# A change to a kernel

A Trainium2 kernel in raw Bass. Each change is traced through the code before it is run; then its result is given, and at the end why.

## The inputs

From the reference program:

~~~python
D_MODEL = 1024
BATCH = 1
SEQ = 256
DEPTH = 2
N_EVEN = (DEPTH + 1) // 2
N_ODD = DEPTH // 2
EPS = 1e-6
GDN_HEADS = D_MODEL // 256
GDN_DK = 128
GDN_DV = 128
GDN_CONV = 4
GDN_CHUNK = 64
SB_HEADS = D_MODEL // 128
SB_DH = 64
SB_BLOCK = 128
RET_HEADS = D_MODEL // 256
RET_DK = 256
RET_DV = 512
RET_CHUNK = 128
ROPE_BASE = 10000.0
FFN_HIDDEN = ((8 * D_MODEL // 3 + 255) // 256) * 256
GDN_QK = GDN_HEADS * GDN_DK
GDN_VW = GDN_HEADS * GDN_DV
SB_W = SB_HEADS * SB_DH
HYB_SPLITS = (GDN_QK, GDN_QK, GDN_VW, GDN_VW, GDN_HEADS, GDN_HEADS, SB_W, SB_W, SB_W)
HYB_IN = sum(HYB_SPLITS)
CONV_CH = 2 * GDN_QK + GDN_VW
MIX_W = GDN_VW + SB_W
RET_QK = RET_HEADS * RET_DK
RET_VW = RET_HEADS * RET_DV
RET_SPLITS = (RET_QK, RET_QK, RET_VW, RET_VW)
RET_IN = sum(RET_SPLITS)
MIX_WIDTH = D_MODEL
LRU_WIDTH = MIX_WIDTH // 2
LRU_BLOCKS = 8
LRU_BLOCK_DIM = LRU_WIDTH // LRU_BLOCKS
CONV_WIDTH = 4
LRU_C = 8.0
N_HEADS = 8
HEAD_DIM = (MIX_WIDTH - LRU_WIDTH) // N_HEADS
def setup_inputs(seed=0):
    out = dict(first_inputs(seed))
    for name, value in second_inputs(seed + 1).items():
        if name != "x":
            out[name + "_2"] = value
    return out
def setup_inputs(seed=0):
    import zlib
    import numpy as np
    out = dict(_drawn_inputs(seed))
    spreads = {}
    factors = {'sb_q_norm': 4.908,
     'sb_k_norm': 5.047,
     'lru_ba_2': 24.877,
     'lru_bx_2': 8.0,
     'cmp_pos_k_2': 33.556,
     'cmpk_b1_2': 50.342,
     'cmpk_b2_2': 64.0,
     'cmp_pos_v_2': 4.536,
     'cmpv_b1_2': 6.725,
     'cmpv_b2_2': 4.46,
     'gn_lru_g_2': 5.456,
     'gn_nsa_g_2': 5.116}
    for name, (base, spread) in spreads.items():
        noise = np.random.default_rng([zlib.crc32(name.encode()), seed]).standard_normal(out[name].shape)
        drawn = base * np.exp(spread * noise) if base else spread * noise
        out[name] = __import__('jax').numpy.asarray(drawn.astype(out[name].dtype))
    for name, factor in factors.items():
        out[name] = (out[name] * factor).astype(out[name].dtype)
    return out
~~~

## The kernel

This version passes the check below. Parts that the changes do not touch are left out, as marked.

~~~python
from contextlib import ExitStack
import numpy as np
import concourse.bass as bass
from concourse import mybir
F32 = mybir.dt.float32
F32R = mybir.dt.float32r
U32 = mybir.dt.uint32
ALU = mybir.AluOpType
AF = mybir.ActivationFunctionType
AX = mybir.AxisListType
P = 128
T = 256
# ... lines 13 to 20 left out
NRAW = 4
# ... lines 22 to 25 left out
UNIT = 1024
# ... lines 27 to 50 left out
class Signal:
    def __init__(self, handle):
        self.handle, self.value, self.at, self.known = handle, 0, {}, False
    def up(self, name=None):
        self.value += 1
        if name is not None:
            self.mark(name)
        return self.handle, 1
    def mark(self, name):
        if self.known:
            assert self.at[name] == self.value, (name, self.at[name], self.value)
        self.at[name] = self.value
    def __getitem__(self, name):
        return self.handle, self.at[name] if self.known else 1
    @property
    def now(self):
        assert self.value > 0
        return self.handle, self.value
class Trio:
    def __init__(self, name, make):
        self.pe, self.act, self.dve = (Signal(make(f"{name}_{e}")) for e in ("pe", "act", "dve"))
class Quiet:
    def then_inc(self, *a):
        return self
# ... lines 75 to 79 left out
class Weave:
    def __init__(self):
        self.live = []
    def add(self, strand):
        self.live.append(strand)
    def run(self, steps):
        for _ in range(steps):
            if not self.live:
                return
            g = self.live.pop(0)
            try:
                next(g)
                self.live.append(g)
            except StopIteration:
                pass
# ... lines 95 to 98 left out
    def finish(self):
        while self.live:
            self.run(1)
def in_turn(*strands):
    strands = list(strands)
    while strands:
        for g in list(strands):
            try:
                next(g)
# ... lines 108 to 114 left out
class Room:
# ... lines 116 to 127 left out
    def mark(self):
        return [s[0] for s in self.spans]
# ... lines 130 to 138 left out
def program(nc, dr, out):
    ctx = ExitStack()
    def sem(name):
        return ctx.enter_context(nc.semaphore(name))
# ... lines 143 to 165 left out
    keepm, keepr = place("keep", 1024), place("keep_r", 1024, F32R, o_keep)
    o_oh = at[0]
    ohm, ohr0 = place("oh", 1024), place("oh_r0", 1024, F32R, o_oh)
    rawm = place("raw", NRAW * UNIT)
# ... lines 170 to 175 left out
    raws = [rawm[:, i * UNIT:(i + 1) * UNIT] for i in range(NRAW)]
    ident, ones, iota, tri = (cst0[:, quarter(i)] for i in range(4))
    cact, epsc, lneps = small_v[:, 132:140], small_v[:, 140:141], small_v[:, 141:142]
    gmat = gmem.rearrange("p (t e) -> p t e", t=T)
    def bank(i, k=1):
        return PS[:, i, :] if k == 1 else PS[:, i:i + k, :]
    def top(i):
        return gmem[:, 32768 - 1024 * (i + 1):32768 - 1024 * i]
    def col(name, i=0, n=1):
        a = COL[name][0] + i
        return cols[:, a:a + n]
    def row(name, a=0, n=None):
        o, k = ROW[name]
        n = k if n is None else n
        return dr["rows"][o + a:o + a + n].partition_broadcast(P)
    def const(name, n=None):
        o, k = CST[name]
        return dr["cst"][:, o:o + (n or k)]
    units, scaled, plain, whole = [], {}, set(), set()
    BACK = list(range(NEXP - 4, NEXP)) + list(range(NEXP - 4))
    FIRST = [(m, q) for m in (2, 0, 3, 1) for q in range(4)]
# ... lines 197 to 212 stand in the diff
    units += [(dr["hyb_out"][k], UNIT) for k in HYB_OUT]
    ffn_out = [dr["ffn_out"][l].rearrange("(k p) n -> k p n", p=P) for l in range(2)]
    units += [(dr["ffn_in"][0][m], UNIT) for m in range(2 * FM)] + [(ffn_out[0][k], UNIT) for k in range(FM)]
    units += [(dr["ret_qk"][i], UNIT) for i in range(16)]
    units += [(dr["ret_a"][n][i], UNIT) for n in range(8) for i in range(4)]
    ret_out = dr["ret_w_out"][0].rearrange("(k p) n -> k p n", p=P)
    units += [(ret_out[k], UNIT) for k in range(16)]
    units += [(dr["ffn_in"][1][m], UNIT) for m in range(2 * FM)] + [(ffn_out[1][k], UNIT) for k in range(FM)]
    for l in range(2):
        units += [(dr["w_in2c"][l, i], UNIT) for i in MIX_COLS[0:8]]
        units += [(dr["w_in2a"][l][i][:, 0:280 * n], 280 * n) for i, n in enumerate((3, 3, 2))]
        whole.update(range(len(units) + 2, len(units) + 5))
        units += [(dr["w_in2c"][l, i], UNIT) for i in MIX_COLS[8:16]]
        w_out2 = dr["w_out2"][l].rearrange("(k p) n -> k p n", p=P)
        for n in range(2):
            for i in range(2):
                scaled[len(units)] = [(512 * k, 512 * k + 512, col(f"gnl{l}", 2 * i + k)) for k in range(2)]
                units.append((dr["w_out2a"][l, n, i], UNIT))
        for k in range(4, 8):
            scaled[len(units)] = [(0, UNIT, col(f"gnn{l}", k - 4))]
            units.append((w_out2[k], UNIT))
        units += [(dr["wq"][l, i], UNIT) for i in range(16)]
        units += [(dr["uv"][l][e, :, 0:1024], UNIT) for e in range(NEXP)]
        units += [(dr["uv"][l][e, :, 1024:2048], UNIT) for e in BACK]
    NU = len(units)
# ... lines 238 to 244 stand in the diff
        return wr[:, k, 0, 0:n], wr[:, k, 1, 0:n]
    class Ahead:
        def __init__(self):
            self.unit, self.next = -1, 0
        def step(self):
            self.unit += 1
        def to_split(self, step=1):
            self.unit += step
# ... lines 253 to 259 stand in the diff
    N = Trio("norm", sem)
    C = Trio("conv", sem)
    G = Trio("gdn", sem)
    K = Trio("stick", sem)
    A = Trio("ada", sem)
    R = Trio("ret", sem)
    S = Trio("nsa", sem)
    L = Trio("lru", sem)
    Q = Trio("route", sem)
    Z = Trio("spread", sem)
    trios = [W, X, N, C, G, K, A, R, S, L, Q, Z]
    raw_in = [sem(f"raw_in{i}") for i in range(NRAW)]
    aux_in = [sem(f"aux_in{i}") for i in range(NAUX)]
# ... lines 273 to 278 stand in the diff
    zeroed, kin_made = Signal(sem("zeroed")), Signal(sem("kin_made"))
    spilled = [sem(f"spilled{i}") for i in range(8)]
    back_in = [sem(f"back_in{i}") for i in range(8)]
    out_sem = sem("out_sem")
    M = Room(gmem, [(0, 32768 - 4096)])
    con = M.get(11 * 128, (11, 128))
    maskneg, sbmask, negtri, negones = (con[:, i, :] for i in range(4))
    alog, dtb, gdnn, sbq, sbk = M.get(4), M.get(4), M.get(128), M.get(64), M.get(64)
    gabw = M.get(64, (8, 8))
    hy_h = M.get(2048, (2, 1024))
    oab = hy_h
    qkv = [M.get(1024, (4, 256)) for _ in range(3)]
    gate = M.get(1024, (2, 512))
# ... lines 292 to 298 stand in the diff
    M.back(m1)
    sk_qT, sk_kT = M.get(1024, (4, 256)), M.get(1024, (4, 256))
    sk_aT = M.get(3072, (8, 384))
    sk_ta, sk_sp = (v.rearrange("p a n -> p (a n)")[:, 0:768].rearrange("p (h t) -> p h t", h=2) for v in sqkv[0:2])
    gfour = [M.get(512, (4, 128)) for _ in range(23)]
    gsq = gfour[0:4]
    ktok, vb, vnew = gfour[4:6], gfour[6:8], gfour[8:10]
    ET, LT, AT = gfour[0:2], gfour[10:12], gfour[12:14]
    NT, Dm, DT = gfour[14:16], gfour[16:18], gfour[18:20]
    qd, wT, S1 = gfour[20], gfour[21], gfour[22]
    kbe, kdec = gfour[2], gfour[3]
    Xm = ET
    gb = M.get(8 * 9)
    g_, beta, gcs, gtot, eg, ekd, be = (gb[:, 8 * i:8 * i + 8] for i in range(7))
    g3, beta3, gc3, ekd3, be3 = (v.rearrange("p (a h) -> p a h", a=2) for v in (g_, beta, gcs, ekd, be))
    nf0 = ohm
    hy_tmp = gmem[:, 0:2048].rearrange("p (a n) -> p a n", a=2)
    M = Room(gmem, [(2 * FM * 256, 32768 - 10240)])
    ff_aux = M.get(NAUX * UNIT, (NAUX, UNIT))
# ... lines 318 to 324 left out
    re_aux = M.get(NAUX * UNIT, (NAUX, UNIT))
# ... lines 326 to 334 left out
    rob = [v[:, 512 * i:512 * i + 512] for v in (keepm, ohm, crf, rcon) for i in range(2)]
# ... lines 336 to 381 left out
    keep = keepm.rearrange("p (j t) -> p j t", j=4)
# ... lines 383 to 419 left out
    for e in range(NEXP):
# ... lines 421 to 423 left out
        PACE.append(n)
        done_ += n
    def order(s):
        bg = Weave()
        s["prologue"]()
        s["first_sums"]()
        for i, (m, q) in enumerate(FIRST):
            s["modulate"](m, q)
            if i == 11:
                s["first_norm"](0)
        s["first_norm"](1)
        for p in range(6):
            for i in range(2):
                s["qkv"](p, i)
                bg.run(3)
            if p % 2:
                bg.add(s["conv"](p // 2))
        for i in range(4):
            s["gate_rows"](i)
            bg.run(3)
            if i in (1, 2):
# ... lines 445 to 459 stand in the diff
                bg.add(stick)
        for i, (m, q) in enumerate(THIRD):
            s["modulate"](m, q)
            if i % 2:
                bg.run(6)
            if i == 11:
                s["add_up"](ADDED[0])
        bg.until_done(stick)
        s["hybrid_turn"](1)
        s["add_up"](ADDED[1])
        for k in HYB_OUT[0:4]:
            s["hybrid_out"](k)
            bg.run(4)
        bg.finish()
        s["hybrid_turn"](0)
        for k in HYB_OUT[4:8]:
            s["hybrid_out"](k)
        for l in range(2):
            s["ada_norm"](("ffn", l))
            if l == 0:
                bg.add(s["mods"](0))
            for m in range(FM):
                for i in range(2):
                    s["ffn_in"](l, m, i)
                bg.run(1)
            for k in range(FM):
                s["ffn_out"](l, k)
                bg.run(1)
            bg.finish()
            if l == 0:
                retention(s, bg)
        for l in range(2):
# ... lines 492 to 494 left out
            for p in range(8):
                for i in range(2):
                    s["peer_q"](l, p, i)
                    bg.run(1)
                if p == 0:
                    bg.add(routing(s, l))
            for e in range(NEXP):
                s["peer_u"](l, e)
                bg.run(PACE[e])
            bg.finish()
# ... lines 505 to 569 left out
    def retention(s, bg):
# ... lines 571 to 575 left out
        bg.add(scores)
        bg.add(s["mods"](1))
        for n in range(4):
            for i in range(4):
                s["ret_v"](n, i)
                bg.run(2)
        bg.until_done(scores)
        products = s["ret_products"]()
        for u in range(16):
            s["ret_g"](u // 4, u % 4)
            if u < 8:
                next(products)
                next(products)
            elif u == 8:
                s["ret_root"]()
            elif u < 15:
# ... lines 592 to 594 left out
            bg.run(1)
        bg.until_done(products)
        s["ret_scale"](6)
        s["ret_scale"](7)
        for k in range(16):
            s["ret_out"](k)
            if k < 2:
                s["ret_turn"](6 + k)
            if k == 8:
                bg.finish()
    def routing(s, l):
        yield from s["scan"](l)
        yield from s["router"](l, 0)
        yield from in_turn(s["spread"](l, 0), s["router"](l, 1))
        yield from s["spread"](l, 1)
    turn_banks = {("ffn", 0): (4, 6), "ret": (2, 4), ("ffn", 1): (4, 6), ("l1", 0): (6, 0), ("l1", 1): (6, 0), ("l2", 0): (4, 6)}
    def bias_of_norm(tag):
        late = xr.rearrange("p s k t -> p (s k t)")[:, 3072:4096]
        return late if tag[0] == "l2" else keepr
    def turn_bank(tag, a, g):
        return turn_banks[tag][a] + g
    norms = {"hyb": (hy_h, hy_sh, hy_aa), ("ffn", 0): (ff_h, top(1), top(2)), "ret": (re_h, top(4), top(5)),
             ("ffn", 1): (ff_h, top(7), top(8))}
    mod_rows = [(hy_sh, 0), (hy_aa, 1)] + [(top(i), 2 + i) for i in range(4)]
    def mod_dst(m):
        return mod_rows[m // 2][0][:, 512 * (m % 2):512 * (m % 2) + 512]
    def mod_bank(m):
        return FIRST.index((m, 0)) // 4 % 2 if m < 4 else m % 2
    MODS = [(0, 10), (0, 11)] + [(1, m) for m in range(12)]
    MOD_PARTS = [range(8), range(8, 14)]
    def ada_dst(n):
        return top(3 + n // 2)[:, 512 * (n % 2):512 * (n % 2) + 512]
    def is_scale(n):
        return n // 2 in (2, 5)
    def tensor_program(pe):
        n_unit = [0]
        drained = {}
        def claim(*banks):
            for b in banks:
                if b in drained:
                    pe.wait_ge(*drained.pop(b))
        def mm(o, pairs, first=True, final=True, skip=False):
            for i, (a, b) in enumerate(pairs):
                ins = pe.matmul(o, a, b, start=first and i == 0, stop=final and i == len(pairs) - 1,
                                skip_group_check=skip)
            return ins
        def mm3(o, triples, first=True, final=True, skip=False):
            pairs = []
# ... lines 643 to 649 left out
        def next_unit():
            j = n_unit[0]
            n_unit[0] += 1
            pe.wait_ge(*W.dve[j])
            return (j, *halves_of(j))
        fresh = []
        def col_unit(o, src):
            j, hi, lo = next_unit()
            hi, lo = (v.rearrange("p (k n) -> p k n", k=KD) for v in (hi, lo))
            if fresh:
                early_unit(hi, lo, src, o, o).then_inc(*W.pe.up(j))
                return
            mm3(o, [(hi[:, k, :], lo[:, k, :], src[:, 0, k, :], src[:, 1, k, :])
                    for k in range(KD)]).then_inc(*W.pe.up(j))
# ... lines 664 to 673 left out
        def wide_unit(b, src):
# ... lines 675 to 677 left out
            if fresh:
                early_unit(hi, lo, src, both_[:, 0, :], both_[:, 1, :]).then_inc(*W.pe.up(j))
# ... lines 680 to 683 left out
            ins.then_inc(*W.pe.up(j))
        def row_unit(banks, src, i, of, n, kn, ku):
# ... lines 686 to 692 left out
            ins.then_inc(*W.pe.up(j))
        def out_unit(b, src, k, k0, of):
            j, hi, lo = next_unit()
            if fresh:
# ... lines 697 to 708 left out
                ins.then_inc(*W.pe.up(j))
# ... lines 710 to 715 left out
            ins.then_inc(*W.pe.up(j))
        def out_last(b, c_of, ks, sig, ready=None):
            held = [next_unit() for _ in ks]
            for a in range(2):
                for n in range(2):
                    e = slice(512 * n, 512 * n + 512)
                    for k, (j, hi, lo) in zip(ks, held):
# ... lines 723 to 725 left out
                        ins = mm3(bank(b + 2 * a + n), [(ch[:, quarter(a)], cl[:, quarter(a)], hi[:, e], lo[:, e])],
                                  False, k == ks[-1], True)
                        if (a, n) == (1, 1):
                            ins.then_inc(*W.pe.up(j))
                    if (a, n) != (1, 1):
                        ins.then_inc(*X.pe.up(("half", sig, a, n)))
        def rows_of(src):
            return lambda k: (src[:, 0, k, :], src[:, 1, k, :])
        def turn4(b, src, t0, sig):
            for j in range(4):
                ins = pe.transpose(bank(b)[:, quarter(j)], src[:, t0 + 128 * j:t0 + 128 * j + 128], ident)
            ins.then_inc(*sig)
        def prologue():
            pe.wait_ge(*X.act["cact"])
        def first_sums():
            pass
        def modulate(m, q):
# ... lines 743 to 749 stand in the diff
            pe.wait_ge(raw_in[j % NRAW], 16 * (j // NRAW + 1))
            mm(bank(b), [(bc(cact[:, 2 * q + k:2 * q + k + 1], [P, P]), raws[j % NRAW][:, k * 512:(k + 1) * 512])
                         for k in range(2)], q == 0, q == 3, True).then_inc(*W.pe.up(j))
            if q == 3:
                drained[b] = X.dve["mod", m]
# ... lines 755 to 761 stand in the diff
            pass
        def first_norm(g):
            if g == 0:
                pe.wait_ge(start_in, 16)
            else:
                busy(3, 2)
            for a in range(2):
                pe.wait_ge(*N.dve["hyb", "h", a, g])
                b = 4 + 2 * a + g
                claim(b)
                turn4(b, hy_h[:, a, :], 512 * g, N.pe.up(("hyb", "t", a, g)))
                drained[b] = N.dve["hyb", "lo", a, g]
            if g:
                fresh.append("hyb")
        def norm_turn(tag, src, diag):
            bias = bias_of_norm(tag)
            pe.wait_ge(*N.dve[tag, "bias"])
# ... lines 779 to 793 left out
        def ada_norm(tag):
            norm_turn(tag, norms[tag][0], mod_diag)
            fresh.append(tag)
# ... lines 797 to 830 left out
        def gdn():
# ... lines 832 to 845 left out
            for a in range(2):
                for c, src in enumerate((k_, v_)):
# ... lines 848 to 954 left out
        def stick():
            sq, sk, sv_ = sqkv
            yield
            for c, src in enumerate((sq, sk)):
# ... lines 959 to 966 left out
            for g0 in range(0, 8, 2):
# ... lines 968 to 979 left out
                pe.wait_ge(*K.dve["sp", g0])
# ... lines 981 to 990 left out
            for a in range(2):
                claim(2 + a)
                for hh in range(8):
                    e = slice(64 * hh, 64 * hh + 64)
                    pairs = [(sk_aT[:, hh, quarter(a)], sv_[:, 0, e])]
                    if a:
                        pairs.append((sk_aT[:, hh, 256:384], sv_[:, 1, e]))
# ... lines 998 to 1001 left out
        def hybrid_turn(g):
# ... lines 1003 to 1008 left out
            fresh.append("hyo")
        def hybrid_out(k):
# ... lines 1011 to 1014 left out
            elif k == 1:
# ... lines 1016 to 1036 left out
        def ffn_out_(l, k):
# ... lines 1038 to 1044 left out
            elif k == FM - 3:
# ... lines 1046 to 1072 left out
        def ret_products():
            pe.wait_ge(*R.dve["AT", 3])
            pe.wait_ge(*X.act["rv", 3, 1])
            for hh in range(4):
                for a in range(2):
# ... lines 1078 to 1081 left out
                    if a:
                        pairs.append((rAT[:, hh, 256:384], rv[:, 1, e]))
# ... lines 1084 to 1105 left out
        def ret_out_(k):
# ... lines 1107 to 1112 left out
            elif k == 13:
# ... lines 1114 to 1116 left out
        def mix_start(l):
            if l == 0:
# ... lines 1119 to 1125 left out
                fresh.append("x2")
            else:
                fresh.append(("l2", 0))
# ... lines 1129 to 1142 left out
        def cmp_hidden(l):
            claim(7)
            pe.wait_ge(cmp_in[l], 64)
            pe.wait_ge(*kin_made[l])
# ... lines 1147 to 1198 left out
        def att_scores(l, st):
# ... lines 1200 to 1203 left out
            pe.wait_ge(*zeroed[l, "kz"])
# ... lines 1205 to 1256 left out
        def early_half(l, a, units_):
# ... lines 1258 to 1264 left out
            for k, j, hi, lo in units_:
# ... lines 1266 to 1268 left out
                if a == 0:
                    ins.then_inc(*W.pe.up(j))
        def first_half(l, a, units_):
            for k, j, hi, lo in units_:
# ... lines 1273 to 1276 left out
                if a == 0:
                    ins.then_inc(*W.pe.up(j))
# ... lines 1279 to 1282 left out
        def mix_out(l, k):
# ... lines 1284 to 1287 left out
            elif k == 6:
# ... lines 1289 to 1294 left out
        def peer_start(l):
            fresh.append(("l1", l))
# ... lines 1297 to 1351 left out
        def peer_v(l, e):
# ... lines 1353 to 1359 left out
            if e == 0:
# ... lines 1361 to 1371 left out
                ins.then_inc(*W.pe.up(j))
# ... lines 1373 to 1379 left out
            ins.then_inc(*W.pe.up(j))
# ... lines 1381 to 1383 left out
        order({"prologue": prologue, "first_sums": first_sums, "first_norm": first_norm, "modulate": modulate, "ada_norm": ada_norm, "qkv": qkv_, "conv": conv,
               "gate_rows": gate_rows, "gab_rows": gab_rows, "stick_rows": stick_rows, "gdn": gdn, "stick_q": stick_q, "stick": stick, "add_up": add_up,
# ... lines 1386 to 1397 left out
    def scalar_program(act):
# ... lines 1399 to 1401 left out
        def split(step=1):
            for j in ahead.to_split(step):
# ... lines 1404 to 1406 left out
                act.wait_ge(raw_in[j % NRAW], 16 * (j // NRAW + 1))
                if k >= NSPLIT:
                    act.wait_ge(*W.pe[halved[k - NSPLIT]])
                hi = halves_of(j)[0]
                *first, (a, b, c) = parts_of(j)
                for a_, b_, c_ in first:
                    f(hi[:, a_:b_], raws[j % NRAW][:, a_:b_], AF.Identity, scale=c_)
                if c is None:
                    f(hi[:, a:b], raws[j % NRAW][:, a:b], AF.Copy).then_inc(*W.act.up(j))
                else:
                    f(hi[:, a:b], raws[j % NRAW][:, a:b], AF.Identity, scale=c).then_inc(*W.act.up(j))
        def done():
            return W.pe[ahead.unit]
# ... lines 1420 to 1422 left out
        def inverse_root(T_, name, v):
            act.wait_ge(*T_.dve[name, "var"])
            f(v, v, AF.Ln).then_inc(*T_.act.up())
            act.wait_ge(*T_.act.now)
# ... lines 1427 to 1438 left out
        def prologue():
            act.wait_ge(col_in, 16)
            f(cact, col("c", 0, 8), AF.Silu).then_inc(*X.act.up("cact"))
# ... lines 1442 to 1452 left out
        def row_scale(tag, v, bias, scale, diag, a):
            f(v, v, AF.Ln, scale=scale, bias=bias).then_inc(*N.act.up())
            act.wait_ge(*N.act.now)
            f(v, v, AF.Exp, scale=-0.5).then_inc(*N.act.up((tag, "root", a)))
            if diag:
                act.wait_ge(*N.act.now)
# ... lines 1459 to 1464 left out
        def modulate(m, q):
            split()
        def ada_norm(tag):
            name = {("ffn", 0): ("hyb out",), "ret": ("ffn out", 0), ("ffn", 1): ("ret out",)}[tag]
            used = {("ffn", 0): hy_tmp, "ret": ff_h, ("ffn", 1): re_tmp}[tag]
            for a in range(2):
                part = small_v[:, 4 + a:5 + a]
                for n in range(2):
                    i, e = 2 * a + n, slice(512 * n, 512 * n + 512)
                    act.wait_ge(*X.dve[(*name, i)])
                    f(used[:, a, e], x[:, a, e], AF.Square,
                      accum_out=small_v[:, i:i + 1]).then_inc(*N.act.up((tag, "sq", i)))
                    act.wait_ge(*N.act.now)
# ... lines 1478 to 1512 left out
        def gdn():
# ... lines 1514 to 1527 left out
            for i in range(4):
# ... lines 1529 to 1531 left out
                act.wait_ge(*G.act.now)
# ... lines 1533 to 1587 left out
        def add_up(m):
            pass
        def stick():
# ... lines 1591 to 1597 left out
            for c, dst in enumerate((sk_qT, sk_kT)):
# ... lines 1599 to 1601 left out
            for g0 in range(0, 8, 2):
                z = PS[:, 2:4, 0:384]
                act.wait_ge(*K.pe["z", g0])
                if g0:
                    act.wait_ge(*K.dve["sp", g0 - 2])
                f(sk_ta, z, AF.Abs).then_inc(*K.act.up())
                act.wait_ge(*K.act.now)
                f(sk_ta, sk_ta, AF.Exp, scale=-1.0).then_inc(*K.act.up())
                act.wait_ge(*K.act.now)
# ... lines 1611 to 1730 left out
        def mix_col(l, i):
# ... lines 1732 to 1740 left out
            for j in range(i - 3 if i == 15 else i - 1, i + 1):
# ... lines 1742 to 1746 left out
                elif c < 8:
                    f(gl[:, c - 4, :], src, AF.Gelu_apprx_tanh, bias=bias).then_inc(*X.act.up(("col", l, j)))
                elif c < 12:
                    f(nqT[:, c - 8, :], src, AF.Identity, bias=qb8[:, 4 * l + c - 8:4 * l + c - 7],
                      scale=0.125).then_inc(*X.act.up(("col", l, j)))
                elif c in (12, 15):
# ... lines 1753 to 1762 left out
        def cmp_hidden(l):
            act.wait_ge(*S.pe["h", l])
            for i in range(2):
# ... lines 1766 to 1769 left out
                else:
                    act.wait_ge(*zeroed[l, "hv"])
                    f(hv4[:, :, :, 0:15], bc(h.unsqueeze(2), [64, 2, 4, 15]), AF.Gelu_apprx_tanh,
                      bias=col(f"b1v{l}")[r]).then_inc(*S.act.up(("h", l, 1)))
        def cmp_out(l):
            act.wait_ge(*S.pe["kv", l])
            act.wait_ge(*zeroed[l, "kc"])
# ... lines 1777 to 1781 left out
        def lru_decay(l):
            for j, (dst, bias) in enumerate(((ra, "ba"), (ri, "bx"))):
# ... lines 1784 to 1850 left out
        def mix_out(l, k):
            if k == 4:
                split()
            elif k < 7:
# ... lines 1855 to 1889 left out
        def spread(l, a):
            act.wait_ge(*Q.dve["keep", l, a])
            for i in range(34):
                if i < 32:
# ... lines 1894 to 1896 left out
                    elif a:
# ... lines 1898 to 1901 left out
                    act.wait_ge(*Z.act.now)
# ... lines 1903 to 1918 left out
        def peer_u(l, e):
# ... lines 1920 to 1928 left out
            late.append(e)
# ... lines 1930 to 1933 left out
        def halve(l, e):
            act.wait_ge(*X.dve["w", l, e])
            if e >= 3:
                act.wait_ge(*W.pe[base_v[l] + e - 3])
# ... lines 1938 to 1951 left out
        order({"prologue": prologue, "first_sums": first_sums, "first_norm": first_norm, "modulate": modulate, "ada_norm": ada_norm, "qkv": qkv_, "conv": conv,
               "gate_rows": gate_rows, "gab_rows": gab_rows, "stick_rows": stick_rows, "gdn": gdn, "stick_q": stick_q, "stick": stick, "add_up": add_up,
# ... lines 1954 to 1965 left out
    def vector_program(dve):
# ... lines 1967 to 1975 left out
        def own(T_):
            dve.wait_ge(*T_.dve.now)
        def split(step=1):
            for j in ahead.to_split(step):
                hi, lo = halves_of(j)
                if j in whole:
                    dve.wait_ge(raw_in[j % NRAW], 16 * (j // NRAW + 1))
                    dve.wait_ge(*W.pe[halved[place_of[j] - NSPLIT]])
                    dve.tensor_copy(hi, raws[j % NRAW][:, 0:units[j][1]]).then_inc(*W.dve.up())
                    own(W)
                else:
                    dve.wait_ge(*W.act[j])
                *first, (a, b, c) = parts_of(j)
                for a_, b_, c_ in first:
                    stt(lo[:, a_:b_], raws[j % NRAW][:, a_:b_], c_, hi[:, a_:b_].bitcast(F32), ALU.mult, ALU.subtract)
                if c is None:
                    tt(lo[:, a:b], raws[j % NRAW][:, a:b], hi[:, a:b].bitcast(F32), ALU.subtract).then_inc(*W.dve.up(j))
                else:
                    stt(lo[:, a:b], raws[j % NRAW][:, a:b], c, hi[:, a:b].bitcast(F32), ALU.mult,
                        ALU.subtract).then_inc(*W.dve.up(j))
        def done():
            return W.pe[ahead.unit]
# ... lines 1998 to 2023 left out
        def softplus(T_, name, v, tmp):
# ... lines 2025 to 2045 left out
            stt(v, v, 0.0, q, ALU.max, ALU.add).then_inc(*T_.dve.up((name, "sp")))
# ... lines 2047 to 2072 left out
                ts(qb8[:, 4 * l:4 * l + 4], col(f"bin{l}", 8, 4), 0.125, None, ALU.mult).then_inc(*L.dve.up())
            softplus(L, "lam", lam8, lamt)
            own(L)
            ts(lam8, lam8, -8.0, None, ALU.mult).then_inc(*L.dve.up("lam"))
        def first_sums():
            v, t, y = (small_v[:, i:i + 2] for i in (2, 4, 0))
            dve.wait_ge(*N.act["hyb", "sq", 1])
            ts(v, v, 1.0 / D, EPS, ALU.mult, ALU.add).then_inc(*N.dve.up())
            newton(N, ("hyb", "rstd"), y, v, t)
        def modulate(m, q):
            if m == 1 and q > 1:
                ahead.step()
            else:
                split()
            if m in ADDED:
                j = ahead.unit
                dve.wait_ge(raw_in[j % NRAW], 16 * (j // NRAW + 1))
                acc = ada_acc[m]
# ... lines 2091 to 2108 stand in the diff
                    own(X)
                    stt(d, d, 1.0, hy_nm[:, 512 * (m - 2):512 * (m - 2) + 512], ALU.add,
                        ALU.mult).then_inc(*X.dve.up(("aa", m - 2)))
                    e = slice(512 * (m - 2), 512 * (m - 2) + 512)
                    own(X)
                    own(N)
                    for a in range(2):
                        stt(hy_h[:, a, e], x[:, a, e], small_v[:, a:a + 1], hy_aa[:, e], ALU.mult,
                            ALU.mult).then_inc(*N.dve.up())
                if m in (0, 1):
                    e = slice(512 * m, 512 * m + 512)
                    own(X)
                    own(N)
                    for a in range(2):
                        tt(hy_h[:, a, e], hy_h[:, a, e], hy_sh[:, e], ALU.add).then_inc(*N.dve.up(("hyb", "h", a, m)))
                if m == 1:
# ... lines 2125 to 2130 stand in the diff
            tmp = sk_aT.rearrange("p h t -> p (h t)")[:, 0:1024]
            dve.wait_ge(hyb_in, 112)
            stt(sbq, sbq, 0.125, sbk, ALU.mult, ALU.mult).then_inc(*K.dve.up())
            dve.wait_ge(*K.act["sq", 0])
            dve.tensor_reduce(small_v[:, 44:60], tmp.rearrange("p (h e) -> p h e", e=64), AX.X,
                              ALU.add).then_inc(*K.dve.up(("ss", 0)))
        def first_norm(g):
            for a in range(2):
                lo_of("hyb", xr, a, g, 4 + 2 * a + g)
        def ada_norm(tag):
            norm_lo(tag)
            if tag == ("ffn", 0):
                zero(ff_b, [P, 2, 512]).then_inc(*A.dve.up(("zero", 0)))
            if tag == "ret":
                zero(re_b, [P, 2, 512]).then_inc(*A.dve.up(("zero", 1)))
            split(0)
        def qkv_(p, i):
# ... lines 2148 to 2294 left out
        def stick():
# ... lines 2296 to 2311 left out
            for c, dst in enumerate((sk_qT, sk_kT)):
# ... lines 2313 to 2322 left out
            for g0 in range(0, 8, 2):
# ... lines 2324 to 2330 left out
                for c in (0, 2):
                    tt(dg[:, :, c, :], dg[:, :, c, :], mk, ALU.mult).then_inc(*K.dve.up(("sp", g0) if c else None))
# ... lines 2333 to 2348 left out
        def residual(name, gt, tmp, tag=None):
            ahead.step()
            for a in range(2):
                for n in range(2):
# ... lines 2353 to 2360 left out
                    if tag:
                        if i == 0 and A.dve.value:
                            dve.wait_ge(*A.dve.now)
# ... lines 2364 to 2370 left out
        def hybrid_out(k):
            if k == 3:
                residual("hyb out", top(0), hy_tmp, ("ffn", 0))
            elif k == 2:
# ... lines 2375 to 2379 left out
        def mods(part):
            own_b, acc = bias_of[part], acc_of[part]
# ... lines 2382 to 2389 left out
            for n in MOD_PARTS[part]:
                i = n % 2
                for q in range(4):
# ... lines 2393 to 2399 left out
                    for k in range(2):
                        if q + k:
                            own(A)
                        stt(acc[:, i, :], slot_[:, k * 512:(k + 1) * 512], cact[:, 2 * q + k:2 * q + k + 1],
                            own_b[:, i, :] if q + k == 0 else acc[:, i, :], ALU.mult,
# ... lines 2405 to 2428 left out
        def ffn_out_(l, k):
# ... lines 2430 to 2435 left out
            elif k == FM - 2:
# ... lines 2437 to 2492 left out
        def ret_out_(k):
            if k < 14:
                split()
            elif k == 14:
# ... lines 2497 to 2521 left out
        def mix_conv(l, m):
            d = xc[:, m, :]
            dve.wait_ge(*X.act["col", l, 2 + m])
            dve.wait_ge(*zeroed[l, "pad"])
# ... lines 2526 to 2574 left out
        def cmp_scores(l):
            e = csc[:, :, :, 0:15]
            mx, sm_, inv = (cmx[:, i] for i in range(3))
            dve.wait_ge(*zeroed[l, "pad"])
# ... lines 2579 to 2658 left out
        def mix_out(l, k):
            if k == 4:
                split()
            elif k == 5:
# ... lines 2663 to 2727 left out
        def top16(heads, rows_of):
            for h in heads:
                pair = rows_of(h)
                at_ = [Q.dve.now, Q.dve.now]
                for step in range(5):
                    if step == 3:
                        yield
                    for r, (vals, v16, i16_) in enumerate(pair):
# ... lines 2736 to 2738 left out
                        elif step in (1, 4):
# ... lines 2740 to 2744 left out
                        at_[r] = Q.dve.now
# ... lines 2746 to 2819 left out
        def spread(l, a):
            dve.wait_ge(*Q.dve["keep", l, a])
            for i in range(34):
                if i < 32:
# ... lines 2824 to 2826 left out
                    elif a:
                        dve.wait_ge(*Z.pe[l, 0, 30 + i])
                    elif g:
# ... lines 2830 to 2864 left out
        def peer_v(l, e):
# ... lines 2866 to 2872 left out
            elif e + 1 < NEXP:
# ... lines 2874 to 2876 left out
        order({"prologue": prologue, "first_sums": first_sums, "first_norm": first_norm, "modulate": modulate, "ada_norm": ada_norm, "qkv": qkv_, "conv": conv,
               "gate_rows": gate_rows, "gab_rows": gab_rows, "stick_rows": stick_rows, "gdn": gdn, "stick_q": stick_q, "stick": stick, "add_up": add_up,
               "hybrid_turn": hybrid_turn, "hybrid_out": hybrid_out, "mods": mods, "ffn_in": ffn_in,
               "ffn_out": ffn_out_, "ret_qk": ret_qk, "ret_scores": ret_scores, "ret_v": ret_v,
               "ret_products": ret_products, "ret_g": ret_g, "ret_root": ret_root, "ret_scale": ret_scale, "ret_turn": ret_turn, "ret_out": ret_out_,
               "mix_start": mix_start, "mix_col": mix_col, "mix_rows": mix_rows, "mix_conv": mix_conv,
               "cmp_hidden": cmp_hidden, "cmp_out": cmp_out, "cmp_scores": cmp_scores, "cmp_turn": cmp_turn,
               "cmp_values": cmp_values, "lru_gates": lru_gates, "lru_decay": lru_decay, "lru_powers": lru_powers,
               "lru_input": lru_input, "lru_scan": lru_scan, "lru_y": lru_y, "lru_lo": lru_lo, "lru_norm": lru_norm,
               "att_scores": att_scores, "att_exp": att_exp, "att_turn": att_turn, "att_values": att_values,
               "mix_out_a": mix_out_a, "mix_sum_a": mix_sum_a, "nsa_turn": nsa_turn, "mix_half": mix_half, "mix_out": mix_out,
               "layer_norm": layer_norm, "peer_start": peer_start, "peer_q": peer_q, "scan": scan,
               "router": router, "spread": spread, "peer_u": peer_u, "peer_turn": peer_turn, "peer_v": peer_v,
               "peer_end": peer_end})
    def sync_program(sp):
        n_load = [0]
        def load():
            j = n_load[0]
            n_load[0] += 1
            if j >= NU:
# ... lines 2897 to 2903 stand in the diff
            if e >= NEXP:
                return
            if e == 4:
                sp.wait_ge(*Z.dve["g", l, 1, 31])
            if e >= 8:
                sp.wait_ge(*X.dve["c", l, e - 8])
            sp.wait_ge(*spills(l, BACK[e]))
            sp.dma_start(gel[e % 8], gs[BACK[e]]).then_inc(back_in[e % 8], 16)
        for j in range(NRAW):
            load()
        for j in range(NU):
            for l in range(2):
                if j == base_v[l] - NEXP - 9:
                    sp.wait_ge(*N.dve[("l1", l), "x", 1])
                    sp.dma_start(xs, xmem).then_inc(xs_out[l], 16)
                if j == base_v[l] - 1:
                    for e in range(4, 8):
# ... lines 2921 to 2924 left out
        for a in range(2):
            sp.wait_ge(*N.dve[("l2", 1), "x", a])
            sp.dma_start(out[128 * a:128 * a + 128, :], x[:, a, :]).then_inc(out_sem, 16)
        sp.wait_ge(out_sem, 32)
    def pool_program(pool):
        def load(dst, src, s):
            pool.dma_start(dst, src).then_inc(s, 16)
        load(cols, dr["cols"], col_in)
        load(cst0, dr["cst"][:, 0:512], start_in)
        load(x, dr["x"].rearrange("(a p) n -> p a n", p=P), x_in)
        load(hy_sh, row("ada_b0", 0, 1024), sh_in)
        load(hy_aa, row("ada_b0", 1024, 1024), sh_in)
        load(hy_nm, row("nm0"), sh_in)
        pool.wait_ge(*W.pe[15])
        o = CST["maskneg"][0]
        load(con, dr["cst"][:, o:o + 11 * 128].rearrange("p (a b) -> p a b", a=11), hyb_in)
        load(gabw, dr["gabw"], hyb_in)
        for v, name in ((alog, "alog"), (dtb, "dtb"), (gdnn, "gdnn"), (sbq, "sbq"), (sbk, "sbk")):
            load(v, row(name), hyb_in)
# ... lines 2944 to 2949 stand in the diff
                if n - MOD_PARTS[part][0] >= 2:
                    pool.wait_ge(*A.dve["bias", n - 2])
                else:
                    pool.wait_ge(*A.dve["zero", part])
                of, m = MODS[n]
                o = ROW[f"ada_b{of}"][0] + 512 * m
                load(bias_of[part][0:1, n % 2, :], dr["rows"][o:o + 512].unsqueeze(0), bias_in[n % 2])
                for q in range(4):
                    u = 4 * n + q
                    if u - 4 * MOD_PARTS[part][0] >= NAUX:
                        pool.wait_ge(*A.dve["aux", u - NAUX])
                    load(aux_of[part][:, u % NAUX, :], dr["ada_w"][of, m, q], aux_in[u % NAUX])
        pool.wait_ge(*N.pe["hyo", "t", 1, 0])
        pool.wait_ge(*K.act["o", 1])
        pool.wait_ge(*X.dve["hyb out", 3])
        aux(0)
        pool.wait_ge(*X.dve["ffn out", 0, 3])
        o = CST["cos"][0]
        load(rcon, dr["cst"][:, o:o + 1536], ret_in)
        aux(1)
        for l in range(2):
# ... lines 2971 to 2974 left out
            load(w1, dr["cmp_w1"][l].rearrange("p l i n -> p l (i n)"), cmp_in[l])
            load(w2, dr["cmp_w2"][l], cmp_in[l])
            load(b2v, row(f"b2v{l}"), cmp_in[l])
            o = CST["cmpb"][0]
            load(ccon, dr["cst"][:, o:o + 246], cmp_in[l])
            pool.memset(kin, 0.0).then_inc(*zeroed.up((l, "kin")))
            pool.memset(lcb[:, :, 0:3], 0.0).then_inc(*zeroed.up())
            pool.memset(cscm, 0.0).then_inc(*zeroed.up((l, "pad")))
            pool.memset(kcT, 0.0).then_inc(*zeroed.up((l, "kc")))
            pool.memset(hvm, 0.0).then_inc(*zeroed.up((l, "hv")))
            for g in range(2):
                pool.wait_ge(*zeroed.now)
                pool.memset(kz[64 - 64 * g:128 - 64 * g, g], 0.0).then_inc(*zeroed.up((l, "kz") if g else None))
            load(wab, dr["lru_w"][l].rearrange("m p n -> p m n"), lru_in[l])
            pool.wait_ge(*X.act["col", l, 1])
            pool.wait_ge(*zeroed[l, "hv"])
            for i, (src, pos) in enumerate(((0, "posk"), (1, "posv"))):
                for g in range(2):
                    r = slice(64 * g, 64 * g + 64)
                    k4 = kv[r, src, :].rearrange("p (c l) -> p l c", l=16)
                    for half in range(2):
                        pb = bc(col(f"{pos}{l}", 16 * half, 16)[r].unsqueeze(2), [64, 16, 15])
                        if i + g + half:
                            pool.wait_ge(*kin_made.now)
                        pool.tensor_tensor(kin[r, i, 16 * half:16 * half + 16, 15 * g:15 * g + 15],
                                           k4[:, :, half:half + 15], pb,
                                           ALU.add).then_inc(*kin_made.up(l if i + g + half == 3 else None))
            load(alr[:, 0:3072], const("alibi0", 3072), att_in[l])
            load(ident_r, const("ident"), att_in[l])
            load(btok, row(f"btok{l}"), att_in[l])
            if l:
                pool.wait_ge(*N.dve[("l2", 0), "x", 1])
            load(l1g, row(f"l1g{l}"), ln1_in[l])
            load(l1b, row(f"l1b{l}"), ln1_in[l])
            pool.wait_ge(*N.dve[("l1", l), "h", 1, 1])
            load(skT, dr["subk"][l].rearrange("c p k -> p c k"), sub_in[l])
            load(i16, const("iota16"), sub_in[l])
            pool.wait_ge(*Z.dve["g", l, 1, 31])
            pool.wait_ge(*W.pe[base_v[l] - 1])
            pool.wait_ge(xs_out[l], 16)
            load(xrf[:, 0:2048], xs, ln2_in[l])
            load(l2g, row(f"l2g{l}"), ln2_in[l])
            load(l2b, row(f"l2b{l}"), ln2_in[l])
    programs = (sync_program, scalar_program, vector_program, pool_program, tensor_program)
    for run in programs:
        run(Quiet())
    for s in [zeroed, kin_made] + [e for t in trios for e in (t.pe, t.act, t.dve)]:
        s.value, s.known = 0, True
    with ctx:
        block = ctx.enter_context(nc.Block())
        @block.sync
        def _(eng):
            sync_program(eng)
        @block.scalar
        def _(eng):
            scalar_program(eng)
        @block.vector
        def _(eng):
            vector_program(eng)
        @block.gpsimd
        def _(eng):
            pool_program(eng)
        @block.tensor
        def _(eng):
            tensor_program(eng)
def constants():
    c = np.zeros((P, N_CST), np.float32)
# ... lines 3042 to 3056 left out
        same = (i[:, None] // (2 * s)) == (i[None, :] // (2 * s))
# ... lines 3058 to 3093 left out
def arrays_of(inp):
# ... lines 3095 to 3117 left out
    order = np.concatenate([np.arange(1024), q, kc, ks, kw, vc, vs, vw, 2304 + np.arange(24)])
# ... lines 3119 to 3123 left out
    for l in range(2):
# ... lines 3125 to 3133 left out
        for j, n in enumerate("kv"):
# ... lines 3135 to 3143 left out
        for j, n in enumerate(("lru_wa_2", "lru_wx_2")):
# ... lines 3145 to 3156 left out
    ada = inp["ada_w"].reshape(2, 4, 2, P, 12, 512).transpose(0, 4, 1, 3, 2, 5).reshape(2, 12, 4, P, UNIT)
    hw, rw = inp["hyb_w_in"][0], inp["ret_w_in"][0]
    ffn_in = np.stack([col_units(inp["ffn_w_in"][l]) for l in range(2)])
    ffn_in = ffn_in.reshape(2, 2, FM, P, UNIT).transpose(0, 2, 1, 3, 4).reshape(2, 2 * FM, P, UNIT)
    return {
        "x": inp["x"][0], "ada_w": ada, "hyb_qkv": col_units(hw[:, 0:1536]),
        "hyb_a": np.stack([row_units(hw[:, a:a + 512], 2) for a in (1536, 2056, 2568, 3080)]),
# ... lines 3164 to 3177 left out
def kernel(**inputs):
# ... lines 3179 to 3181 left out
    arrays, dr = {}, {}
    for name, a in arrays_of({k: np.asarray(v) for k, v in inputs.items()}).items():
        arrays[f"in_{name}"] = np.ascontiguousarray(a)
        dr[name] = nc.dram_tensor(f"in_{name}", a.shape, F32, kind="ExternalInput").ap()
    out = nc.dram_tensor("out_0", (T, D), F32, kind="ExternalOutput").ap()
    program(nc, dr, out)
    r = _run(nc, [arrays], core_ids=[0])
    return r.results[0]["out_0"].reshape(1, T, D)
~~~

## The check

Each version is built for the chip and then run in the instruction-level simulator with its race detector on. The run must end, and the outputs must be finite and agree with the reference within bounds. A version can fail by a data race, a semaphore race, a deadlock, NaN or inf, wrong values, a read of memory that it has not written, or a refusal by the build. The simulator fills memory that was never written with NaN and refuses most reads of bytes that still belong to an earlier tile.

## Change 1, to the kernel above

~~~diff
--- before.py
+++ after.py
@@ -197,16 +197,21 @@
     SECOND = [(m, q) for m in (4, 5) for q in range(4)]
     THIRD = [(m + i, q) for m in (6, 8) for q in range(4) for i in range(2)]
     ADDED = (7, 9)
-    added = set()
+    POOLED = (4, 5)
+    added, pooled_units = set(), set()
     def add_plain(blocks):
         for m, q in blocks:
-            (added if m in ADDED else plain).add(len(units))
+            (added if m in ADDED else pooled_units if m in POOLED else plain).add(len(units))
             units.append((dr["ada_w"][0, m, q], UNIT))
     add_plain(FIRST)
     units += [(dr["hyb_qkv"][i], UNIT) for i in range(12)]
     units += [(dr["hyb_a"][0][i], UNIT) for i in range(4)]
-    add_plain(SECOND)
-    units += [(dr["hyb_a"][c][i], UNIT) for c in range(1, 4) for i in range(4)]
+    pool_unit = {}
+    for r_ in range(12):
+        units.append((dr["hyb_a"][1 + r_ // 4][r_ % 4], UNIT))
+        if r_ < len(SECOND):
+            pool_unit[SECOND[r_]] = len(units)
+            add_plain(SECOND[r_:r_ + 1])
     add_plain(THIRD)
     HYB_OUT = (4, 5, 6, 7, 0, 1, 2, 3)
     NEAR = len(units)
@@ -238,7 +243,7 @@
     base_v = [NU - 3 * NEXP - 43, NU - NEXP]
     def parts_of(j):
         return scaled.get(j, [(0, units[j][1], None)])
-    halved = [j for j in range(NU) if j not in plain | added]
+    halved = [j for j in range(NU) if j not in plain | added | pooled_units]
     place_of = {j: k for k, j in enumerate(halved)}
     def halves_of(j):
         n, k = units[j][1], place_of[j] % NSPLIT
@@ -253,7 +258,7 @@
             far = 2 if self.unit < NEAR else NSPLIT - 1
             while self.next <= min(self.unit + far, NU - 1):
                 self.next += 1
-                if self.next - 1 not in plain | added:
+                if self.next - 1 not in plain | added | pooled_units:
                     yield self.next - 1
     W = Trio("unit", sem)
     X = Trio("main", sem)
@@ -273,6 +278,7 @@
     bias_in = [sem("bias_in0"), sem("bias_in1")]
     start_in, hyb_in, sh_in, rows_in = sem("start_in"), sem("hyb_in"), sem("sh_in"), sem("rows_in")
     col_in, x_in = sem("col_in"), sem("x_in")
+    summed = Signal(sem("summed"))
     mod_in, nm1_in, ret_in = sem("mod_in"), sem("nm1_in"), sem("ret_in")
     cmp_in, lru_in, att_in, ln1_in, sub_in, ln2_in, xs_out = (
         [sem(f"{n}{l}") for l in range(2)] for n in ("cmp_in", "lru_in", "att_in", "ln1_in", "sub_in", "ln2_in", "xs_out"))
@@ -292,7 +298,7 @@
     sqkv = [M.get(1024, (2, 512)) for _ in range(3)]
     gab = M.get(16, (2, 8))
     gabT = M.get(256)[0:8]
-    ada_acc = {m: keepm[:, 512 * i:512 * i + 512] for i, m in enumerate(ADDED)}
+    ada_acc = {m: keepm[:, 512 * i:512 * i + 512] for ms in (ADDED, POOLED) for i, m in enumerate(ms)}
     m1 = M.mark()
     hy_sh, hy_aa, hy_nm = M.get(D), M.get(D), M.get(D)
     hy_cb = [M.get(4 * 259, (4, 259)) for _ in range(3)]
@@ -445,15 +451,15 @@
                 s["gab_rows"](i - 1)
         bg.finish()
         bg.add(s["gdn"]())
-        for i, (m, q) in enumerate(SECOND):
-            if i > 1:
-                bg.run(3)
-            s["modulate"](m, q)
         stick = s["stick"]()
         for c in range(3):
             for i in range(4):
                 s["stick_rows"](c, i)
-                bg.run(3)
+                bg.run(5)
+                if 4 * c + i < len(SECOND):
+                    s["modulate"](*SECOND[4 * c + i])
+                if (c, i) in ((2, 0), (2, 3)):
+                    s["add_up"](POOLED[i // 3])
             if c == 0:
                 s["stick_q"]()
             if c == 1:
@@ -743,7 +749,7 @@
             j = n_unit[0]
             n_unit[0] += 1
             b = mod_bank(m)
-            if m in ADDED:
+            if m in ADDED + POOLED:
                 return
             if q == 0:
                 claim(b)
@@ -755,7 +761,7 @@
         def add_up(m):
             b = mod_bank(m)
             claim(b)
-            pe.wait_ge(*X.dve["acc", m])
+            pe.wait_ge(*(summed["acc", m] if m in POOLED else X.dve["acc", m]))
             mm(bank(b), [(ones, ada_acc[m])]).then_inc(*X.pe.up(("added", m)))
             drained[b] = X.dve["mod", m]
         def stick_q():
@@ -2091,18 +2097,17 @@
                 for k in range(2):
                     r, c = raws[j % NRAW][:, k * 512:(k + 1) * 512], cact[:, 2 * q + k:2 * q + k + 1]
                     if q + k == 0:
+                        dve.wait_ge(*X.pe["added", POOLED[ADDED.index(m)]])
                         ts(acc, r, c, None, ALU.mult).then_inc(*X.dve.up())
                     else:
                         own(X)
                         stt(acc, r, c, acc, ALU.mult, ALU.add).then_inc(*X.dve.up(("used", j) if k else None))
                 if q == 3:
                     X.dve.mark(("acc", m))
-            elif q == 3:
+            elif q == 3 and m not in POOLED:
                 d = mod_dst(m)
                 if m == 2:
                     dve.wait_ge(sh_in, 48)
-                if m == 4:
-                    dve.wait_ge(mod_in, 48)
                 dve.wait_ge(*done())
                 tt(d, d, bank(mod_bank(m)), ALU.add).then_inc(*X.dve.up(("mod", m)))
                 if m in (2, 3):
@@ -2125,6 +2130,8 @@
                     split(0)
         def add_up(m):
             d = mod_dst(m)
+            if m == POOLED[0]:
+                dve.wait_ge(mod_in, 48)
             dve.wait_ge(*X.pe["added", m])
             tt(d, d, bank(mod_bank(m)), ALU.add).then_inc(*X.dve.up(("mod", m)))
         def stick_q():
@@ -2897,7 +2904,7 @@
                 return
             if j >= NRAW:
                 k = j - NRAW
-                sp.wait_ge(*(X.dve["used", k] if k in added else (W.pe if k in plain else W.dve)[k]))
+                sp.wait_ge(*(X.dve["used", k] if k in added else summed["used", k] if k in pooled_units else (W.pe if k in plain else W.dve)[k]))
             src, n = units[j]
             sp.dma_start(raws[j % NRAW][:, 0:n], src).then_inc(raw_in[j % NRAW], 16)
         def reload(l, e):
@@ -2944,6 +2951,21 @@
         for i in range(3):
             load(top(i), row("ada_b0", 1024 * (2 + i), 1024), mod_in)
         load(nf0, row("nf0"), rows_in)
+        pool.wait_ge(*X.act["cact"])
+        for m, q in SECOND:
+            j, acc = pool_unit[m, q], ada_acc[m]
+            pool.wait_ge(raw_in[j % NRAW], 16 * (j // NRAW + 1))
+            for k in range(2):
+                r, c = raws[j % NRAW][:, k * 512:(k + 1) * 512], cact[:, 2 * q + k:2 * q + k + 1]
+                if q + k == 0:
+                    pool.tensor_scalar(acc, r, c, None, ALU.mult).then_inc(*summed.up())
+                else:
+                    pool.wait_ge(*summed.now)
+                    pool.tensor_scalar(r, r, c, None, ALU.mult).then_inc(*summed.up())
+                    pool.wait_ge(*summed.now)
+                    pool.tensor_tensor(acc, acc, r, ALU.add).then_inc(*summed.up(("used", j) if k else None))
+            if q == 3:
+                summed.mark(("acc", m))
         def aux(part):
             load(top(5 if part == 0 else 8), row("nm1" if part == 0 else "nf1"), nm1_in)
             for n in MOD_PARTS[part]:
~~~

### Trace

1. The hunks in diff order.
- Units: m 4 and 5 become `POOLED`. Their eight units go to `pooled_units` and interleave after the first eight `hyb_a` units of c = 1, 2. `pool_unit` keeps the indices.
- `halved` and `to_split` skip the pooled units.
- `summed = Signal(sem("summed"))` is a new counter.
- `ada_acc` gives 4 and 7 `keepm[:, 0:512]`, and 5 and 9 `keepm[:, 512:1024]`.
- `order`: SECOND moves into the stick_rows loop, with `add_up(4)` at (2,0) and `add_up(5)` at (2,3).
- PE: `modulate` returns early for pooled m, and `add_up` waits on `summed["acc", m]`.
- DVE: a wait on `X.pe["added", ...]` before each ADDED accumulator starts. The pooled final add moves to `add_up` with the `mod_in` wait.
- Sync: reuse of a pooled raw slot waits on `summed["used", k]`.
- Pool: a loop of multiply, scale in place and add, over raws and acc.

2. Unit order. The old list had the 8 SECOND units, then 12 `hyb_a` units. The new one alternates: r_ = 0 appends `hyb_a[1][0]`, then (4,0); r_ = 7 appends `hyb_a[2][3]`, then (5,3); r_ = 8..11 append `hyb_a[3]` alone. In `order`, iteration 4c+i runs `stick_rows(c, i)` and then `modulate(*SECOND[4c+i])` while 4c+i < 8. The two sequences agree on the first, a middle (r_ = 4, m = 5, q = 0) and the last trip. `pool_unit[...] = len(units)` is taken before `add_plain` appends, so it names the right unit. PE's `n_unit` advances before the early return. This closes.

3. `add_up` indices: (2,0) gives `POOLED[0 // 3]` = 4, and (2,3) gives `POOLED[3 // 3]` = 5. Each follows its last modulate at 4c+i = 3 and 7. The accumulators are reused by 7 and 9, and the new DVE wait on `added` for 4 and 5 (`ADDED.index(7)` = 0, `ADDED.index(9)` = 1) orders that write after PE's read. This closes.

4. Pool operands. `tensor_scalar` and `tensor_tensor` take raws, `cact` and `keepm`, all on-chip non-PSUM buffers (`raws` are slices of a `place` buffer, `keepm` likewise). The Trainium skill bars GpSimd from PSUM only, and `bank(...)` does not appear in the loop. `cact` is written by ScalarE, and `pool.wait_ge(*X.act["cact"])` orders it. The raw slot is guarded by `raw_in[j % NRAW]`. The operands are legal.

5. `mod_in`. The three `load(top(i), ..., mod_in)` calls give 48 and are issued on Pool before the new loop. DVE waits for 48 in `add_up(4)`, before it adds into `mod_dst(4)`. This closes.

6. Signal accounting. The programs are walked twice. `for run in programs: run(Quiet())` is a dry pass that fills `at` and advances `value`. Then `for s in [zeroed, kin_made] + [e for t in trios for e in (t.pe, t.act, t.dve)]: s.value, s.known = 0, True` resets the counters for the real pass. `zeroed` and `kin_made`, the other standalone Signals, are listed by hand. Is `summed` in that list? `trios = [W, X, N, C, G, K, A, R, S, L, Q, Z]` does not hold it, and no hunk touches the reset line. So `summed` enters the real pass with its dry-pass value and `known` False.

7. The dry-pass value. For each m there are 8 (q, k) trips. The first makes one `up`; the other seven make two each: 1 + 14 = 15. Two m values give 30. During the dry pass `Quiet` swallows the waits, so nothing shows.

8. The real pass on Pool. Trip m = 4, q = 0, k = 0: `pool.tensor_scalar(acc, r, c, ...).then_inc(*summed.up())` moves `value` to 31 and increments the hardware semaphore by 1, from 0 to 1. Trip k = 1: `pool.wait_ge(*summed.now)` takes `(handle, self.value)`, that is a wait for 31. The semaphore holds 1. No other engine increments `summed`; Sync and PE only wait on it. Even the whole loop would add only 30. Pool stops at this wait for ever. The mark assertion cannot catch it, since `mark` tests `self.known` first.

9. The readers. `__getitem__` returns `self.at[name] if self.known else 1`, so `summed["used", k]` and `summed["acc", m]` all become waits for 1. Does that cause a race before the hang? Sync's reload of the slot of the first pooled unit starts after Pool's first operation completed, and Pool issues no further access to raws, since it stands at the wait for 31. PE's `add_up(4)` reads `keepm[:, 0:512]` after its one write completed. That value is an incomplete sum, yet ordered. If Pool were not blocked, the reload would race with the rest of the sum; the block hides that.

10. PE's `add_up(5)` also passes on 1 and reads `keepm[:, 512:1024]`, which Pool has not written in this pass. Whether some earlier left-out line wrote those bytes is not printed. If none did, that is an unwritten read there, before the engines run out of work. This is a possible earlier report under another name.

11. How far the others get. Pool's later loads never issue: `aux(0)`, `rcon` with `ret_in`, the `cmp_in` weights, and the rest. DVE's `mods` strand takes its slots from Pool's `aux_in` loads, and the `bg.run(1)` calls of ffn layer 0 drive that strand. The other engines therefore also stop short of the output: Sync waits for `N.dve[("l2", 1), "x", a]`, which cannot come. The run cannot end.

12. Weighing. The certain fault on every schedule is Pool's unsatisfiable wait for 31 on a semaphore that holds 1, from `summed` missing in the reset list. Behind it lie waits of 1 that release slots and accumulators too early; the read of the second accumulator half could show first as an unwritten read, depending on lines not printed. The forecast is a deadlock.

Verdict before the run: it deadlocks (chance of passing: 2 in 100).

### Result

The version failed with a data race.

~~~text
RaceCondition: Single-core race (core 0)
WRITE(raw_67) without proper synchronization with prior op WRITE(raw_67) that updates raw_in3 to 144, but this WRITE only waited on raw_in3 >= 128. Both are SDMA packets (numbered per (queue, engine) ring, over the whole run, in the order their producers registered them): prior is packets on HWDGE queue of SP (qSPDynamicHW) engines 0,1,2,3,4,5,6,7,8,9,10,11,12,13,14,15 (#35 on engine 0); current is packets on HWDGE queue of SP (qSPDynamicHW) engines 0,1,2,3,4,5,6,7,8,9,10,11,12,13,14,15 (#39 on engine 0): same ring (engine 0), but no packet from #35 up to (not including) #39 carries DMB or WB, [cut]
Prior Instruction I-139 :  SP DMACopy wait:S[unit_dve]>=16 out=[dt.float32@raw_67_set+3072:[[4096, 128], [1, 1024]]] in=[dt.float32@in_ada_w_set+2228224:[[1024, 128], [1, 1024]]] queue=qSPDynamicHW mode=Copy oob_is_err=True cce_op=AluOpType.bypass single_packet=False ant_dge_precooked=True  update:S[raw_in3]+=16
Current Instruction I-147 :  SP DMACopy wait:S[summed]>=1 out=[dt.float32@raw_67_set+3072:[[4096, 128], [1, 1024]]] in=[dt.float32@in_ada_w_set+2490368:[[1024, 128], [1, 1024]]] queue=qSPDynamicHW mode=Copy oob_is_err=True cce_op=AluOpType.bypass single_packet=False ant_dge_precooked=True  update:S[raw_in3]+=16
~~~

## Trying a fix

Step 6 found the fault; step 9 names the waits for 1. I-147 reloads slot 3 with unit 39 on `S[summed]>=1` instead of `summed["used", 35]`; I-139 is unit 35, raising `raw_in3` to 144. The cut message agrees. The repair adds `summed` to the reset list.

~~~diff
--- before.py
+++ after.py
@@ -3041,5 +3041,5 @@
     for run in programs:
         run(Quiet())
-    for s in [zeroed, kin_made] + [e for t in trios for e in (t.pe, t.act, t.dve)]:
+    for s in [zeroed, kin_made, summed] + [e for t in trios for e in (t.pe, t.act, t.dve)]:
         s.value, s.known = 0, True
     with ctx:
~~~

With `summed` reset and known, Pool waits for counts from 1 to 29, each reload waits for the last use of its slot, and both `add_up` calls wait for 15 and 30. The remaining risk is what the early race hid: left-out lines may use `keepm` during the sums, or `stick_rows` may hold bank 0 or 1 when `add_up(4)` runs after row (2, 0). Neither is printed, so passing is likelier than not. Chance of passing: 66 in 100.

The patched version deadlocked.

~~~text
DeadlockException: Deadlock detected!
simulate(): machine quiescent with 21 timeline(s) still parked — deadlock:
  core 0 I-16204: parked on SemWait { wait: SyncWait { sync_type: semaphore, id: 106, ant_name: Some("norm_pe"), wait_mode: sem_ge_imm, wait_value: Some(8), wait_reg: None }, receive_overhead_ns: 8 }
  core 0 I-17224: parked on SemWait { wait: SyncWait { sync_type: semaphore, id: 104, ant_name: Some("main_act"), wait_mode: sem_ge_imm, wait_value: Some(15), wait_reg: None }, receive_overhead_ns: 12 }
  core 0 I-179: parked on SemWait { wait: SyncWait { sync_type: semaphore, id: 102, ant_name: Some("unit_dve"), wait_mode: sem_ge_imm, wait_value: Some(28), wait_reg: None }, receive_overhead_ns: 0 }
[cut]
~~~

### A second try, on top of the first

The first fault is gone; a deadlock it hid shows in the lines before the cut. Sync's I-179 is the load of unit 55, parked on `unit_dve` 28, the count of unit 51, row (2, 3). `norm_pe` 8 is Pool at its wait after the sums. DVE has split unit 50, due at row (2, 0), but not 51, due at row (2, 1); between them stands `add_up(4)`. Likely DVE waits there for `added`, while PE is the engine on `main_act` 15, in `claim(b)` of a bank that ScalarE drains only after rows still to come; those rows need the split of 51. The line `(2, 0)` sets this off. A repair can put both `add_up` calls after row (2, 3), where no row group is unfinished.

~~~diff
--- before.py
+++ after.py
@@ -459,6 +459,7 @@
                 if 4 * c + i < len(SECOND):
                     s["modulate"](*SECOND[4 * c + i])
-                if (c, i) in ((2, 0), (2, 3)):
-                    s["add_up"](POOLED[i // 3])
+                if (c, i) == (2, 3):
+                    for m in POOLED:
+                        s["add_up"](m)
             if c == 0:
                 s["stick_q"]()
~~~

DVE then splits unit 51 and PE issues the last row before either claim, so the suspected cycle is open. Both sums are still added before THIRD, and the waits on `added` keep 7 and 9 behind them in `keepm`. No count changes in total. The risk is that the `main_act` wait belongs to the stick strand, which `bg.run(5)` advances further than before, or that left-out lines use `keepm`; the cut message cannot exclude this. Chance of passing: 64 in 100.

The patched version passed the check.

The run confirms both edits together: `summed` in the reset list cures the race, and with both `add_up` calls after row (2, 3) the deadlock is gone; it was not run on a chip. The bank is printed: `mod_bank(4)` is 0. That PE's wait on `main_act` 15 is the one inside `claim(b)`, and which rows ScalarE still needs before it, were a guess at left-out lines, as was "where no row group is unfinished". Given up is the early `add_up(4)`, which no longer runs among the rows of c = 2.

## Why change 1 failed

A load that overwrites a raw slot must be ordered after the earlier load into that slot has landed. The Trainium skill states that DMAs on one engine are not ordered in completion without a semaphore wait, so issue order from Sync does not supply this. A wait of 1 is already met by Pool's first multiply, on unit 33 in slot 1. That multiply waited only for slot 1, so it tells Sync nothing of slot 3.

The marked count does: Pool reaches it only after it has waited for the slot's own load and read it. Before the change these eight units were plain, and the reload waited on PE's matmul, which had itself waited on `raw_in`. A chip is exposed to the race too. It would also hang, since Pool's next wait is for 31 on a semaphore holding 1 (not run).

The second fault's rule: on each engine a call in `order` that waits holds back that engine's later calls, so its wait may not need work that depends on those later calls.

The trace in hindsight. Step 6 found the missing reset, and steps 7 and 8 count correctly: 30, then a wait for 31. Step 9 went wrong. It asked whether the waits of 1 race, but of the reloads it followed only "Sync's reload of the slot of the first pooled unit" and concluded that "the block hides that". Pool's block keeps Pool itself away from the slots, but it does not order one load into a slot after an earlier one. Running `load()` for a later pooled slot, j = 39, would have shown it.

Step 12 consequently ranked the hang first, although Sync reaches the second write while Pool is merely stuck, before the run can be declared ended.

Step 3 checked `add_up` against the last pooled block and against the reuse of `keepm`, and wrote "This closes." It did not ask what PE and DVE must still do in the rows after (2, 0), and the deadlock came from there. If PE's wait is the one suspected, steps 10 and 11 also run the engines too far: PE and DVE would stop at `add_up(4)` in the first version too, so PE would not reach the read in `add_up(5)`, and DVE would stop before ffn layer 0. The hang of step 8 and the early reads of steps 9 and 10 are absent from the patched version, where `summed` is reset to 0 and known.

To carry over. When waits on a counter can be met too early, as here where a missed reset turns its named waits into waits for 1, follow each of them over several buffer slots, including one DMA overwriting another, before ranking a hang first.
